# A change to a kernel

A Trainium2 kernel in Tile. Each change is traced through the code before it is run; then its result is given, and at the end why.

## The inputs

From the reference program:

~~~python
D_MODEL = 1024
BATCH = 1
SEQ = 512
DEPTH = 2
N_MIXERS = 2
N_POOL_LAYERS = (DEPTH + 1) // 2
N_ATTN_LAYERS = DEPTH // 2
ALPHA = (2.0 * DEPTH) ** 0.25
BETA = (8.0 * DEPTH) ** -0.25
LN_EPS = 1e-5
POOL_WINDOWS = (2, 4, 8, 16)
N_GROUPS = len(POOL_WINDOWS)
GROUP_W = D_MODEL // N_GROUPS
HEAD_DIM = 64
N_HEADS = D_MODEL // (2 * HEAD_DIM)
V_DIM = 2 * HEAD_DIM
D_ATTN = N_HEADS * V_DIM
Q_BLOCK = 128
NUM_BUCKETS = 32
MAX_EXACT = NUM_BUCKETS // 2
MAX_DISTANCE = 128
D_FF = ((int(math.ceil(8 * D_MODEL / 3)) + 255) // 256) * 256
kernel_name = "hybrid_pool_diffattn_deepnorm"
_drawn_inputs = setup_inputs
def setup_inputs(seed: int = 0) -> dict:
    key = jax.random.key(seed)
    ks = jax.random.split(key, 20)
    f32 = jnp.float32
    nrm = lambda k, s: jax.random.normal(k, s, f32)
    x = nrm(ks[0], (BATCH, SEQ, D_MODEL))
    pool_w = nrm(ks[1], (N_POOL_LAYERS, N_GROUPS, GROUP_W, GROUP_W)) * (GROUP_W ** -0.5) * BETA
    pool_scale = 1.0 + 0.02 * nrm(ks[2], (N_POOL_LAYERS, D_MODEL))
    w_qk = nrm(ks[3], (N_ATTN_LAYERS, D_MODEL, 2 * D_ATTN)) * (D_MODEL ** -0.5)
    w_v = nrm(ks[4], (N_ATTN_LAYERS, D_MODEL, D_ATTN)) * (D_MODEL ** -0.5) * BETA
    w_qkv = jnp.concatenate([w_qk, w_v], axis=-1)
    w_o = nrm(ks[5], (N_ATTN_LAYERS, D_ATTN, D_MODEL)) * (D_ATTN ** -0.5) * BETA
    lam_p = 0.1 * nrm(ks[6], (N_ATTN_LAYERS, 4, HEAD_DIM))
    subln_g = 1.0 + 0.02 * nrm(ks[7], (N_ATTN_LAYERS, V_DIM))
    rel_table = 0.5 * nrm(ks[8], (NUM_BUCKETS, N_HEADS))
    w_gate = nrm(ks[9], (DEPTH, D_MODEL, D_FF)) * (D_MODEL ** -0.5) * BETA
    w_up = nrm(ks[10], (DEPTH, D_MODEL, D_FF)) * (D_MODEL ** -0.5) * BETA
    w_down = nrm(ks[11], (DEPTH, D_FF, D_MODEL)) * (D_FF ** -0.5) * BETA
    ln_mix_g = 1.0 + 0.02 * nrm(ks[12], (DEPTH, D_MODEL))
    ln_mix_b = 0.02 * nrm(ks[13], (DEPTH, D_MODEL))
    ln_ffn_g = 1.0 + 0.02 * nrm(ks[14], (DEPTH, D_MODEL))
    ln_ffn_b = 0.02 * nrm(ks[15], (DEPTH, D_MODEL))
    return {"x": x, "pool_w": pool_w, "pool_scale": pool_scale, "w_qkv": w_qkv, "w_o": w_o,
            "lam_p": lam_p, "subln_g": subln_g, "rel_table": rel_table, "w_gate": w_gate,
            "w_up": w_up, "w_down": w_down, "ln_mix_g": ln_mix_g, "ln_mix_b": ln_mix_b,
            "ln_ffn_g": ln_ffn_g, "ln_ffn_b": ln_ffn_b}
def setup_inputs(seed=0):
    import zlib
    import numpy as np
    out = dict(_drawn_inputs(seed))
    spreads = {}
    factors = {'pool_scale': 8.0, 'subln_g': 8.0}
    for name, (base, spread) in spreads.items():
        noise = np.random.default_rng([zlib.crc32(name.encode()), seed]).standard_normal(out[name].shape)
        drawn = base * np.exp(spread * noise) if base else spread * noise
        out[name] = __import__('jax').numpy.asarray(drawn.astype(out[name].dtype))
    for name, factor in factors.items():
        out[name] = (out[name] * factor).astype(out[name].dtype)
    return out
~~~

## The kernel

This version passes the check below. Parts that the changes do not touch are left out, as marked.

~~~python
import math
from contextlib import ExitStack
import numpy as np
import concourse.bass as bass
import concourse.tile as tile
from concourse import mybir
from concourse._compat import with_exitstack
from concourse.masks import make_identity
F32 = mybir.dt.float32
F32R = mybir.dt.float32r
BF16 = mybir.dt.bfloat16
AF = mybir.ActivationFunctionType
ALU = mybir.AluOpType
P = 128
S = 512
D = 1024
# ... lines 17 to 19 left out
SB = S // P
FB = FF // P
# ... lines 22 to 24 left out
GW = D // 4
# ... lines 26 to 32 left out
LINE = 640
OFF = [0, 128, 384, 768]
AOFF = [896, 256, 640, 0]
AW = 1408
NSC = 1280
WARM = 6
WBUFS = 6
RAWS = 5
HALF = FB // 2
# ... lines 42 to 52 stand in the diff
    nc = tc.nc
    keep = ctx.enter_context(tc.tile_pool(name="keep", bufs=1))
    ps = ctx.enter_context(tc.tile_pool(name="ps", bufs=8, space=bass.MemoryType.PSUM))
    dram = ctx.enter_context(tc.tile_pool(name="dram", bufs=1, space=bass.MemoryType.DRAM))
    def bank(name):
        return ps.tile([P, 512], F32, tag="bank", name=name)
    xt = keep.tile([P, 2, 2, KB, 256], F32R, name="xt")
    def region(name):
        return keep.tile([P, 8192], F32R, tag="region", name=name)
    pooled = region("pooled").rearrange("p (i k t) -> p i k t", i=2, k=KB)
    ph, pl = pooled[:, 0], pooled[:, 1]
    def weight_pair(name):
        return tuple(
            keep.tile([P, 1024], F32R, tag=f"w{q}", name=f"{name}{q}", bufs=WBUFS) for q in "hl"
        )
    first_pair = weight_pair("pw0")
    res = keep.tile([P, SB, D], F32, name="res")
# ... lines 70 to 75 left out
    total = wall.shape[0] + EXTRA + SPARE
    shift = []
    sources = {}
    def fetch(upto):
        while fetched[0] < min(upto, total):
            c = fetched[0]
            raw = keep.tile([P, 1024], F32, tag="raw", name=f"raw{c}", bufs=RAWS)
            if c in sources and len(sources[c].shape) == 2:
                raws[c] = raw
                nc.sync.dma_start(out=raw, in_=sources[c])
            elif c in sources:
                src = sources[c]
                raws[c] = raw[:, : 512 * src.shape[1]]
                nc.sync.dma_start(out=raws[c].rearrange("p (j t) -> p j t", t=512), in_=src)
            else:
                raws[c] = raw
                nc.sync.dma_start(out=raw, in_=wall[c - sum(n for a, n in shift if c >= a)])
            fetched[0] += 1
    def split(dst_h, dst_l, src, scale=1.0, low=None):
        if scale != 1.0:
            nc.scalar.mul(dst_h, src, scale)
            nc.vector.scalar_tensor_tensor(
                dst_l, src, scale, dst_h.bitcast(F32), op0=ALU.mult, op1=ALU.subtract
# ... lines 99 to 102 left out
    def cast(upto):
# ... lines 104 to 109 left out
    def ready(upto, low=None):
# ... lines 111 to 121 left out
        nc.tensor.matmul(acc, ah, bh, start=start, stop=False)
        nc.tensor.matmul(acc, ah, bl, start=False, stop=False)
        nc.tensor.matmul(acc, al, bh, start=False, stop=stop)
# ... lines 125 to 142 left out
    def residual(s, d, acc, scale=ALPHA):
        z = res[:, s, d * 512 : (d + 1) * 512]
        nc.vector.scalar_tensor_tensor(z, z, scale, acc, op0=ALU.mult, op1=ALU.add)
# ... lines 146 to 162 left out
    def norm(n, s, done=None):
# ... lines 164 to 173 left out
        halves = [slice(d * 512, (d + 1) * 512) for d in range(2)]
# ... lines 175 to 183 left out
    def affine(n, s):
        z = res[:, s, :]
        gb = gbs[n]
        nc.vector.tensor_tensor(z, z, gb[:, 0, :], op=ALU.mult)
        nc.vector.tensor_tensor(z, z, gb[:, 1, :], op=ALU.add)
    turns = {}
    def turns_of(n, s):
        turns[n, s] = [bank(f"pt{n}_{s}_{i}") for i in range(2)]
        for kk in range(KB):
            nc.tensor.transpose(
                turns[n, s][kk // 4][:, kk % 4 * P : (kk % 4 + 1) * P],
                res[:, s, kk * P : (kk + 1) * P],
# ... lines 196 to 198 left out
    def save_quarters():
        t = keep.tile([P, 2, 4, 256], F32, tag="gb", name=f"saved{len(gbs)}")
        for i in range(2):
            saved[0, i] = t[:, i]
    def turned_half(n, s, i, pt, y=None):
        own = y is not None
        if (s // 2, i) in saved:
            y = saved[s // 2, i][:, :, s % 2 * P : s % 2 * P + P]
        elif not own:
            y = keep.tile([P, 4, P], F32, tag="y", name=f"y{n}_{s}_{i}", bufs=2)
        for k in range(4):
            kk = 4 * i + k
            src = pt[:, k * P : (k + 1) * P]
            g, b = (t[:, n, kk : kk + 1] for t in (gT, bT))
            if own:
                nc.vector.tensor_scalar(
                    y[:, k, :], src, scalar1=g, scalar2=b, op0=ALU.mult, op1=ALU.add
# ... lines 216 to 218 left out
        return y
    def split_turned(s, i, y):
        o = (s % 2) * P
        split(*(xt[:, s // 2, j, 4 * i : 4 * i + 4, o : o + P] for j in range(2)), y)
    def turned(n, s):
        for i, pt in enumerate(turns.pop((n, s))):
            split_turned(s, i, turned_half(n, s, i, pt))
    def turn(n, s):
        turns_of(n, s)
# ... lines 228 to 242 stand in the diff
            nc.gpsimd.dma_start(out=dst[:, c], in_=src[:, c], accum_op=ALU.add)
    def copy_in_dram(dst, src):
        nc.gpsimd.dma_start(out=dst, in_=src)
    def sums_of(b11, b12, b21, b22, t1, t3, t4, t2):
        for step in (
            ((copy_in_dram, t1, b11), (copy_in_dram, t3, b12)),
            ((add_in_dram, t1, b12), (add_in_dram, t3, b22)),
            ((copy_in_dram, t2, t1),),
            ((add_in_dram, t2, b22),),
            ((copy_in_dram, t4, t2),),
            ((add_in_dram, t4, b21),),
        ):
            for f, dst, src in step:
# ... lines 256 to 263 stand in the diff
        for i in range(0, len(chains), 2):
            for _ in zip(*chains[i : i + 2]):
                yield
    ctx.enter_context(tc.manual_schedule())
    with tc.tile_pool(name="pool", bufs=1) as pp:
        nc.scalar.preload_act_table_set("silu_and_others")
        scrow = pp.tile([1, D], F32, name="scrow")
        nc.scalar.dma_start(out=scrow, in_=pscale)
        d0 = pp.tile([16, 4, 16], F32, name="d0")
        nc.scalar.dma_start(out=d0, in_=first)
        for c in (slice(0, 512), slice(512, D)):
# ... lines 275 to 286 left out
        after = pp.tile([P, 144], F32, name="after")
# ... lines 288 to 306 left out
        for i, t in enumerate((lng, lnb)):
# ... lines 308 to 331 left out
        made = {(i, g): bank(f"pool{i}_{g}") for i in range(2) for g in range(4)}
# ... lines 333 to 362 left out
        def shares(half, s, source, a, b, o, first=False):
            for k in range(KB):
                g = k // 2
                c = (k % 2) * 256 + o
                mm(
# ... lines 368 to 372 left out
                    skip_group_check=True,
# ... lines 374 to 383 left out
        def mixed(s, *ds):
# ... lines 385 to 387 left out
            for g in [2 * d + i for d in ds for i in range(2)]:
                h, l = pw[g // 2]
                o = acc[g // 2][:, (g % 2) * GW : (g % 2 + 1) * GW]
                for k in range(2):
                    kk = 2 * g + k
                    c0 = (g % 2) * 512 + k * GW
# ... lines 394 to 459 left out
        second = pp.tile([P, 4, P], F32, name="second")
# ... lines 461 to 480 left out
        line = pp.tile([HEADS, LINE], F32, name="line")
# ... lines 482 to 489 left out
    ROWS = [slice(k, k + n) for k, n in PAIRS]
    def ffn(layer, late):
        n = 2 * layer + 1
        final = n == 2 * DEPTH - 1
        c0 = base[0]
        split_pairs = SPLIT[layer]
        early_sums = layer > 0
        c1 = c0 + 2 * FB + SPARE * layer
        w1 = c1 - (EXTRA + SPARE) * layer
        tt = nc.vector.tensor_tensor
        with tc.tile_pool(name=f"ffn{layer}", bufs=1) as fp:
            hid = fp.tile([P, FB, S], F32, name=f"hid{layer}")
            xs = region(f"xs{layer}").rearrange("p (m i k t) -> p m i k t", m=4, i=2, k=4)
            order = [k + j * HALF for k in range(HALF) for j in range(2)]
            tsum = tsums[layer]
            ssum = dram.tile([P, 2, 2, HALF, 256], F32, name=f"ssum{layer}")
            def block(i, b):
                if PAIRS[i][1] == 2:
                    return wall[w1 + 4 * i + b]
                return wall[w1 + 20 + b // 2][:, (b % 2) * 512 : (b % 2 + 1) * 512]
            items = [(p, i) for p in DOWN for i in range(len(PAIRS))]
            made, drops, prepared = {}, {}, [0, 0]
            fetched_items = [0]
            held = [fetched[0] - divided[0]]
            def fetch_item(j):
                p, i = items[j]
                w = 512 * PAIRS[i][1]
                t = keep.tile([P, 1024], F32, tag="raw", name=f"r{layer}_{j}", bufs=RAWS)[:, :w]
                src = {"P1": 0, "P2": 2, "Q3": 3}
                if p in src:
                    nc.sync.dma_start(out=t, in_=block(i, src[p]))
                else:
                    m = {"Q5": 0, "P6": 3, "P7": 1, "Q4": 2}[p]
                    nc.sync.dma_start(out=t, in_=tsum[m, i, :, :w])
                drops[j] = t
            def refill():
                while held[0] < RAWS:
                    if fetched[0] < c1:
                        fetch(fetched[0] + 1)
                    elif fetched_items[0] < len(items):
                        fetch_item(fetched_items[0])
                        fetched_items[0] += 1
# ... lines 532 to 547 stand in the diff
                    for w in (
                        "low 0, sum 1, cast 1, sum 4, cast 3, cast 4, low 1, sum 2, cast 2, low 3, "
                        "low 2, sum 6, cast 5, cast 6, low 4, low 5, low 6"
# ... lines 551 to 560 stand in the diff
                for d in pair if kind == "sum" else (c,):
                    uses[d] = (kind, j)
            halves = {j: parts[c0 + j] for j in range(divided[0] - c0)}
            finished = set(halves)
            while steps and steps[0][1] in finished:
                steps.pop(0)
            steps = [w for w in steps if w[1] not in finished]
            def advance(upto, strict=False):
                upto = min(upto, len(chunks))
                while not all(j in finished for j in range(upto)):
                    kind, j = steps.pop(1 if strict and steps[0][1] >= upto else 0)
                    c, pair = chunks[j]
                    refill()
                    t = raws[c]
                    if kind == "sum":
                        tt(t, raws[pair[0]], raws[pair[1]], op=ALU.add)
                    elif kind == "cast":
                        halves[j] = weight_pair(f"g{layer}_{j}")
                        nc.scalar.copy(halves[j][0], t)
                    else:
                        h, l = halves[j]
                        tt(l, t, h.bitcast(F32), op=ALU.subtract)
                        finished.add(j)
                    for d in set((c,) + pair):
                        if uses[d] == (kind, j):
                            raws.pop(d)
                            held[0] -= 1
            def ahead(upto):
                advance(upto)
                if upto > len(chunks):
                    prepare(upto - len(chunks), upto - len(chunks))
            def product(acc, j, lo, hi):
                h, l = halves[j]
                for k in range(KB):
                    mm3(
                        wide(acc, lo, hi),
                        (h[:, k * P : (k + 1) * P], l[:, k * P : (k + 1) * P]),
                        x_at(k, lo, hi),
                        k == 0,
                        k == KB - 1,
                    )
            def gated(f, pg, pu):
                sg = keep.tile([P, S], F32, tag="y", name=f"sg{layer}_{f}", bufs=2)
                nc.scalar.activation(sg, pg, AF.Silu)
                tt(hid[:, f, :], sg, pu, op=ALU.mult)
            def quarter(a, i, b):
                return xt[:, a, i, 4 * b : 4 * b + 4, :]
            def spare(row):
                return hid[:, row : row + 2, :].rearrange("p r (a t) -> p (r a) t", a=2)
            def sums_of_x():
                def high(m, t):
                    nc.scalar.copy(xs[:, m, 0], t)
                def low(m, t):
                    tt(xs[:, m, 1], t, xs[:, m, 0].bitcast(F32), op=ALU.subtract)
                if early_sums:
                    r0, r1, r2, r3 = (saved[a, i] for a in (1, 0) for i in range(2))
                    saved.clear()
                else:
                    r0, r1, r2, r3 = spare(4), spare(15), spare(6), spare(17)
                    for a, b, t in ((0, 0, r2), (0, 1, r3), (1, 0, r0), (1, 1, r1)):
                        tt(t, quarter(a, 0, b).bitcast(F32), quarter(a, 1, b).bitcast(F32), op=ALU.add)
                        if b:
# ... lines 623 to 641 stand in the diff
            rows_of = hid.rearrange("p (j k) t -> p j k t", j=2)
            def term_slice(k):
                return slice(k % 2 * 512, (k % 2 + 1) * 512)
            def load_terms(k):
                if k < HALF - 1:
                    c = w1 + 4 * (k // 2)
                    src = wall[c : c + 4][:, :, term_slice(k)].rearrange("(j r) p t -> p j r t", j=2)
                else:
                    src = wall[w1 + 20 : w1 + 22].rearrange("j p (r t) -> p j r t", r=2)
                if k % 2 == 0 and k < HALF - 1:
                    t = rows_of[:, :, 9:11, :]
                else:
                    t = keep.tile([P, 2, 2, 512], F32, tag="gb", name=f"b{layer}_{k}")
                for j in range(2):
                    nc.gpsimd.dma_start(out=t[:, j], in_=src[:, j])
                nc.gpsimd.dma_start(out=t[:, 0], in_=src[:, :, 1], accum_op=ALU.add)
                terms[k] = t
            def add_terms(k):
                if k < HALF - 1:
                    c = w1 + 4 * (k // 2)
                    src = wall[c : c + 4][:, :, term_slice(k)].rearrange("(j r) p t -> p j r t", j=2)
                else:
                    src = wall[w1 + 20 : w1 + 22].rearrange("j p (r t) -> p j r t", r=2)
                if k % 2 == 0 and k < HALF - 1:
                    t = rows_of[:, :, 9:11, :]
                else:
                    t = keep.tile([P, 2, 2, 512], F32, tag="gb", name=f"b{layer}_{k}")
# ... lines 669 to 671 left out
                yield
                q(out=t[:, 0], in_=src[:, :, 1], accum_op=ALU.add)
                q(out=t[:, 1, 0], in_=src[:, 0, 1], accum_op=ALU.add)
                yield
                q(out=t[:, 1, 0], in_=src[:, 1, 1], accum_op=ALU.add)
                yield
# ... lines 678 to 681 left out
                owed.append((dst[2], src[:, 1, 0]))
                yield
            owed = []
            def settle():
                for dst, src in owed:
                    nc.gpsimd.dma_start(out=dst, in_=src, accum_op=ALU.add)
# ... lines 688 to 708 left out
            behind = []
            def weight_sums():
                g = sum_terms(summed_rows[0])
                summed_rows[0] += 1
                next(g)
                behind.append(g)
            def sum_hidden(k):
                first, second = hid[:, k, :256], hid[:, k, 256:]
                a12, a22 = hid[:, k + HALF, :256], hid[:, k + HALF, 256:]
                u = fp.tile([P, 2, 256], F32, tag="u", name=f"u{layer}_{k}", bufs=1)
                v = fp.tile([P, 2, 2, 256], F32R, tag="v", name=f"v{layer}_{k}", bufs=2)
                tt(u[:, 0, :], first, second, op=ALU.subtract)
                tt(second, second, a22, op=ALU.subtract)
                tt(u[:, 1, :], a12, first, op=ALU.subtract)
                tt(u[:, 1, :], u[:, 1, :], second, op=ALU.add)
                yield
                nc.scalar.copy(v[:, :, 0, :], u)
                yield
                tt(v[:, :, 1, :], u, v[:, :, 0, :].bitcast(F32), op=ALU.subtract)
                yield
                nc.scalar.dma_start(out=ssum[:, :, :, k, :], in_=v.bitcast(F32))
            def catch_up():
                for g in list(behind):
                    if next(g, g) is g:
                        behind.remove(g)
            def split_item(j):
# ... lines 735 to 738 left out
                else:
                    h, l = (t[:, :w] for t in weight_pair(f"d{layer}_{j}"))
                split(h, l, drops.pop(j))
                made[j] = (h, l)
            def left(j):
# ... lines 744 to 746 left out
                t = xs[:, j // 2 % 4, :, o : o + m, :]
                if p in ("P7", "Q3"):
                    nc.gpsimd.dma_start(out=t.bitcast(F32), in_=ssum[:, 0 if p == "P7" else 1, :, r, :])
                else:
                    q = slice(r.start + HALF, r.stop + HALF)
                    src = {
                        "P1": hid[:, r, :256], "Q5": hid[:, r, 256:], "P6": hid[:, r, :256],
                        "P2": hid[:, q, :256], "Q4": hid[:, q, 256:],
                    }[p]
                    if p == "P6":
                        tt(src, hid[:, r, 256:], src, op=ALU.subtract)
                    split(t[:, 0], t[:, 1], src)
                made[j] += (t[:, 0], t[:, 1])
            def prepare(upto, lefts):
# ... lines 761 to 765 left out
                while prepared[1] < min(lefts, len(items)):
                    left(prepared[1])
                    prepared[1] += 1
            def plain(f):
                k = f // 2
                j = index[k] + 2 * (f % 2)
                a = (bank(f"g{layer}_{f}"), bank(f"u{layer}_{f}"))
                for i in range(2):
                    product(a[i], j + i, 0, S)
                    ahead(j + i + 5)
                    next(sums, None)
                    catch_up()
                gated(order[f], *a)
                if f % 2:
# ... lines 780 to 786 stand in the diff
                    "P2": [quarter(0, i, 1) for i in range(2)],
                    "Q4": [quarter(1, i, 1) for i in range(2)],
                }
                for m, p in enumerate(("Q5", "P6", "P7", "Q3")):
                    lefts[p] = [xs[:, m, i] for i in range(2)]
                rows = hid[:, k : k + HALF + 1 : HALF, :]
                first, second = rows[:, :, :256], rows[:, :, 256:]
# ... lines 794 to 806 stand in the diff
                        for kk in range(4):
                            c = slice((4 * f + kk) * P, (4 * f + kk + 1) * P)
                            for e, (w, x) in enumerate(((h, xh), (h, xl), (l, xh))):
                                nc.tensor.matmul(
                                    o, w[:, c], x[:, kk, :],
                                    start=p in ("P1", "Q5", "P2") and f + kk + e == 0,
                                    stop=p in ("Q4", "Q3", "P2") and (f, kk, e) == (1, 3, 2),
                                    skip_group_check=True,
                                )
                    acc = both(acc)
                    if p == "P1":
                        tiles[0] = tile_of(0)
                        nc.scalar.copy(both(tiles[0]), acc)
                    elif p == "Q5":
                        nc.scalar.copy(second, acc)
                    elif p == "P6":
                        nc.scalar.copy(first, acc)
                    elif p == "Q3":
                        tt(first, acc, first, op=ALU.subtract)
                    elif p == "P7":
                        tt(second, second, acc, op=ALU.subtract)
                    elif p == "P2":
                        tt(both(tiles[0]), acc, both(tiles[0]), op=ALU.add)
# ... lines 830 to 839 stand in the diff
                    if p == "P2":
                        nc.scalar.activation(tiles[0], tiles[0], AF.Silu)
                    elif p == "Q4":
                        tt(first, both(tiles[0]), first, op=ALU.mult)
# ... lines 844 to 900 stand in the diff
            load_gb(n - 1)
            while behind:
                catch_up()
            fetched[0] = divided[0] = c1 + FB
            def store(s, c):
                nc.sync.dma_start(out=out[s * P : (s + 1) * P, c], in_=res[:, s, c])
            def add_to(s, d, acc, scale=1.0, op=ALU.add):
                z = res[:, s, d * 512 : (d + 1) * 512]
                nc.vector.scalar_tensor_tensor(z, z, scale, acc, op0=ALU.mult, op1=op)
            def multiply(j, accs, which):
                p, i = items[j]
                wh, wl, h, l = made[j]
                first = p in ("P1", "Q5", "P2") and i == 0
                last = i == len(PAIRS) - 1
                m = PAIRS[i][1]
                for s in which:
                    for k in range(m):
                        r = slice(s * P, (s + 1) * P)
                        c = slice(k * 512, (k + 1) * 512)
                        for e, (x, y) in enumerate(((h, wh), (h, wl), (l, wh))):
                            nc.tensor.matmul(
                                accs[s], x[:, k, r], y[:, c],
                                start=first and k == 0 and e == 0,
                                stop=last and k == m - 1 and e == 2,
                                skip_group_check=True,
                            )
            def gained(s, d):
                c = slice(d * 512, (d + 1) * 512)
                tt(res[:, s, c], res[:, s, c], gbs[n - 1][:, 0, c], op=ALU.mult)
            def shifted(s, d):
                c = slice(d * 512, (d + 1) * 512)
                added = s < 2 or d == 1
                nc.vector.scalar_tensor_tensor(
                    res[:, s, c], gbs[n - 1][:, 1, c], ALPHA if added else 1.0, res[:, s, c],
                    op0=ALU.mult, op1=ALU.add,
                )
            gains = {
                ("P1", 1): [(0, 0)], ("P1", 3): [(1, 0)],
                ("Q5", 0): [(2, 1)], ("Q5", 1): [(3, 1)], ("P6", 3): [(0, 1)], ("P6", 4): [(1, 1)],
                ("P7", 3): [(2, 0)], ("P7", 4): [(3, 0)],
            }
            shifts = {
                ("Q3", 0): [(0, 1)], ("Q3", 1): [(1, 1)], ("Q3", 2): [(2, 1)], ("P7", 0): [(3, 1)],
                ("P7", 1): [(0, 0)], ("P7", 2): [(1, 0)], ("P7", 3): [(2, 0)], ("P7", 4): [(3, 0)],
            }
            tail = 5 if final else 3
            banks = {}
            done = store if final else None
            for p in DOWN:
                j0 = DOWN.index(p) * len(PAIRS)
                if p in ("P1", "Q5", "P2"):
                    banks[p] = [bank(f"{p}_{layer}_{s}") for s in range(2)]
                accs = banks[{"P1": "P1", "Q5": "Q5", "Q3": "Q5", "P2": "P2"}.get(p, "P1")]
# ... lines 954 to 1005 left out
    def attention(late):
        n = 2
        with tc.tile_pool(name="attn", bufs=1) as ap:
# ... lines 1009 to 1022 left out
            def scalars():
# ... lines 1024 to 1032 left out
                nc.vector.tensor_scalar(
                    nlam, le[:, 1:2], scalar1=le[:, 0:1], scalar2=-LAMBDA_INIT,
                    op0=ALU.subtract, op1=ALU.add,
                )
                nc.vector.tensor_scalar(
                    gcol, gcol, scalar1=1.0 - LAMBDA_INIT, scalar2=None, op0=ALU.mult
# ... lines 1039 to 1045 left out
            quads = {
                "P1": (0, 0), "Q3": (1, 1), "P2": (1, 0),
            }
            sums = {"Q5": 0, "P6": 1, "P7": 2, "Q4": 3}
            wsum = dram.tile([4, 3, P, 512], F32, name="wsum")
            def quad(r, d):
                return wall[cw + 3 * r : cw + 3 * r + 3][:, :, d * 512 : (d + 1) * 512]
            def outer_sums(h):
                for m, src, add in (
# ... lines 1055 to 1060 left out
                )[h]:
                    if add:
                        nc.gpsimd.dma_start(out=wsum[m], in_=src, accum_op=ALU.add)
# ... lines 1064 to 1067 left out
            for p in OUTER:
                if p == "P7":
                    places["plain"] = c
                    for h in (6, 7):
                        sources[c] = wall[cw + h].rearrange("p (j t) -> p j t", j=2)
                        c += 1
                places[p] = c
                q = wsum[sums[p]] if p in sums else quad(*quads[p])
                for a, b in ((0, 2), (2, 3)):
                    sources[c] = q[a:b].rearrange("j p t -> p j t")
# ... lines 1078 to 1086 stand in the diff
                c = where[0]
                where[0] += count
                return [weights(c + i) for i in range(count)]
            vs, vw, qk, soft, outs, mid, biases = {}, {}, {}, {}, {}, {}, {}
            started = {}
            def start_values(h, j):
                c, i = h // 2, h % 2
                if c not in vw:
                    vw[c] = take(2)
                if j == 0:
                    started[h] = bank(f"v{h}")
# ... lines 1098 to 1108 left out
            def values(h):
# ... lines 1110 to 1112 left out
                vh = ap.tile([P, 2, 256], F32R, tag="vh", name=f"vh{h}", bufs=3)
                vl = ap.tile([P, 2, 256], F32R, tag="vl", name=f"vl{h}", bufs=3)
# ... lines 1115 to 1119 left out
            def query(acc, w, lo, hi):
                wh, wl = w
                for k in range(KB):
                    mm3(
                        wide(acc, lo, hi),
                        (wh[:, k * P : (k + 1) * P], wl[:, k * P : (k + 1) * P]),
                        x_at(k, lo, hi),
# ... lines 1127 to 1151 left out
            def score_block(h, q):
                (qh, ql), (kh, kl) = qk[h, "q"], qk[h, "k"]
                mn, sm, _ = mid[h]
                w = (q + 1) * P
                wide = max(w, 256)
                accs = [bank(f"s{h}_{q}_{c}") for c in range(2)]
# ... lines 1158 to 1175 left out
            def combine(h, q):
                _, sm, w1 = mid[h]
# ... lines 1178 to 1244 left out
            def head_sums(j, rs):
                if not ysum:
                    ysum.append(keep.tile([P, 4, 2, 256], F32R, tag="gb", name="ysum"))
                tt = nc.vector.tensor_tensor
                t = keep.tile([P, 2, 256], F32, tag="y", name=f"hs{j}", bufs=2)
                first, second = kept[:, j, :256], kept[:, j, 256:]
# ... lines 1251 to 1295 left out
            sums = sums_ahead()
            load_gb(n - 1)
            load_bias(0)
            for h in range(HEADS):
# ... lines 1300 to 1316 left out
                next(sums, None)
                accs = [bank(f"{nm}{h}") for nm in "qk"]
                w = take(2)
                if h == 0:
                    query(accs[0], w[0], 0, 256)
                    late()
                    query(accs[1], w[1], 0, 256)
                ready(where[0] + 1)
                query(accs[0], w[0], 256 if h == 0 else 0, 512)
                split_query(h, "q", accs[0])
                if h > 0:
                    transposed(h - 1)
                query(accs[1], w[1], 256 if h == 0 else 0, 512)
                if h == 0:
                    split_query(h, "k", accs[1])
                    start_values(1, 0)
                ready(where[0] + (5 if h == HEADS - 1 else 2))
                if h > 0:
                    split_query(h, "k", accs[1])
                ready(where[0] + (6 if h == HEADS - 1 else 3))
                if h == HEADS - 1:
                    split_sums(0)
                if h > 0:
                    mix(h - 1)
# ... lines 1341 to 1346 stand in the diff
                combine(h, 1)
                score_block(h, 3)
                combine(h, 2)
            a = [bank(f"woA{s}") for s in range(2)]
            for s in range(2):
                outer("P1", s, a[s])
                z = res[:, s, :512]
                nc.vector.scalar_tensor_tensor(z, z, ALPHA, a[s], op0=ALU.mult, op1=ALU.add)
            combine(HEADS - 1, 3)
            last = HEADS - 1
            def added(s, d, acc, scale=1.0, op=ALU.add):
                z = res[:, s, d * 512 : (d + 1) * 512]
                nc.vector.scalar_tensor_tensor(z, z, scale, acc, op0=ALU.mult, op1=op)
            root(last - 1)
            c = [bank(f"woC{s}") for s in range(2)]
            for s in range(2):
                outer("Q5", s, c[s])
            ready(cw + 7)
            outer("P6", 0, a[0])
# ... lines 1366 to 1370 left out
            outer("P6", 1, a[1])
            scaled(last - 1)
            outer("Q3", 0, c[0])
            ready(cw + 9)
            for s in range(2):
                added(s, 1, a[s], ALPHA, ALU.subtract)
            ready(cw + 10)
            mix(last)
            outer("Q3", 1, c[1])
# ... lines 1380 to 1382 left out
            b = [bank(f"woB{s}") for s in range(2)]
            for s in range(2):
                outer("P2", s, b[s])
# ... lines 1386 to 1448 left out
def constants():
    i = np.arange(16)[:, None]
    t = np.arange(16)[None, :]
    first = np.zeros((16, 4, 16), np.float32)
# ... lines 1453 to 1461 left out
def layout(w):
# ... lines 1463 to 1468 left out
    def ffn(layer):
        g = cols(w["w_gate"][layer], P)
        u = cols(w["w_up"][layer], P)
        for k in range(HALF):
            f = [k, k + HALF]
            if k in SPLIT[layer]:
                halves = [m[f][:, :, h : h + 4] for m, h in ((g, 0), (u, 0), (u, 4), (g, 4))]
# ... lines 1476 to 1498 left out
def kernel(**inputs):
# ... lines 1500 to 1502 left out
    first, onehot = constants()
# ... lines 1504 to 1522 left out
    args = [
        nc.dram_tensor(n, a.shape, mybir.dt.from_np(a.dtype), kind="ExternalInput").ap()
        for n, a in arrays.items()
    ]
    args.append(nc.dram_tensor("out", (S, D), F32, kind="ExternalOutput").ap())
# ... lines 1528 to 1531 left out
~~~

## The check

Each version is built for the chip and then run in the instruction-level simulator with its race detector on. The run must end, and the outputs must be finite and agree with the reference within bounds. A version can fail by a data race, a semaphore race, a deadlock, NaN or inf, wrong values, a read of memory that it has not written, or a refusal by the build. The simulator fills memory that was never written with NaN and refuses most reads of bytes that still belong to an earlier tile. Tile gives a tile its slot at its first write; tiles of one tag take their slots in the order in which the code first writes them, while other ready work may be reordered; a deadlock over slots is found when the kernel is built. The race detector takes semaphore waits and drains, with what follows from them, as order. Queue order serves between TensorE's matmuls and transposes, except in the row-tile case below; on another engine it does not order a compute instruction's write after an earlier compute instruction's read, whatever the distance. It also counts as data races, when nothing orders them, two engines on one PSUM bank and 32-partition quadrant, reads included; two matmuls from different row tiles of one tiling mode into one bank and quadrant; and two Pool instructions in which different Q7 cores both read or both write the same 16 partitions, the cores being counted from each operand's start partition. A wait on an engine's compute instruction covers its earlier compute instructions. Most reads of SBUF or PSUM bytes last written under another tensor's name are refused, padding included.

## Change 1, to the kernel above

~~~diff
--- before.py
+++ after.py
@@ -42,11 +42,12 @@
 EXTRA = 8
 OUTER = ("P1", "Q5", "P6", "Q3", "P2", "P7", "Q4")
 DOWN = ("P1", "Q5", "P6", "Q3", "P7", "P2", "Q4")
-SPLIT = tuple(tuple(range(k, HALF)) for k in (2, 1))
-SPARE = 3
-AHEAD = 3
+SPLIT = tuple(tuple(range(k, HALF)) for k in (2, 0))
+SPARE = 9
+AHEAD = 2
 GATE = ("P1", "Q5", "P6", "Q3", "P7", "P2", "Q4")
-FIRST = ("P1", "P2", "P6", "Q5", "P7", "Q3", "Q4")
+FIRST = [(k, p) for k in range(3) for p in ("P1", "P2")]
+FIRST += [(k, p) for p in ("Q5", "P6", "P7", "Q3", "Q4") for k in range(3)]
 PAIRS = [(0, 2), (2, 2), (4, 2), (6, 2), (8, 2), (10, 1)]
 @with_exitstack
 def trunk(ctx, tc, x, wall, pscale, lam_p, subln, table, lng, lnb, first, onehot, out):
@@ -228,15 +229,14 @@
         turned(n, s)
     lines = dram.tile([HEADS, LINE], F32, name="lines")
     tsums = [dram.tile([4, len(PAIRS), P, 1024], F32, name=f"tsum{i}") for i in range(DEPTH)]
-    gsum = dram.tile([4, P, 1024], F32, name="gsum")
+    gsum = dram.tile([3, 4, P, 1024], F32, name="gsum")
     second_wall = wall.shape[0] - 3 * FB
-    def gate_blocks():
-        return [wall[second_wall + 4 + i] for i in range(4)]
-    def gate_piece(p):
-        b = gate_blocks()
-        return {
-            "P1": b[0], "P2": b[3], "Q3": b[2], "Q5": gsum[0], "P6": gsum[1], "P7": gsum[2], "Q4": gsum[3],
-        }[p]
+    def gate_blocks(k):
+        return [wall[second_wall + 4 * k + i] for i in range(4)]
+    def gate_piece(k, p):
+        b = gate_blocks(k)
+        made = {"Q5": 0, "P6": 1, "P7": 2, "Q4": 3}
+        return gsum[k, made[p]] if p in made else b[{"P1": 0, "P2": 3, "Q3": 2}[p]]
     def add_in_dram(dst, src):
         for j in range(2):
             c = slice(j * 512, (j + 1) * 512)
@@ -256,8 +256,10 @@
                 f(dst, src)
             yield
     def sums_ahead():
-        g11, g12, g22, g21 = gate_blocks()
-        chains = [sums_of(g11, g12, g21, g22, gsum[0], gsum[2], gsum[3], gsum[1])]
+        chains = []
+        for k in range(3):
+            g11, g12, g22, g21 = gate_blocks(k)
+            chains.append(sums_of(g11, g12, g21, g22, *(gsum[k, m] for m in (0, 2, 3, 1))))
         for i in range(AHEAD):
             c = wall.shape[0] - FB + 4 * i
             chains.append(sums_of(*(wall[c + j] for j in range(4)), *(tsums[1][m, i] for m in range(4))))
@@ -532,16 +534,26 @@
                     else:
                         return
                     held[0] += 1
-            chunks, index, steps = [], {}, []
+            chunks, index, place, steps = [], {}, {}, []
             def step(kind, j):
                 if kind == "cast" and steps and steps[-1][0] == "low":
                     steps.insert(len(steps) - 1, (kind, j))
                 else:
                     steps.append((kind, j))
-            for k in range(HALF):
+            def straight(c):
+                step("cast", len(chunks))
+                step("low", len(chunks))
+                chunks.append((c, ()))
+            if early_sums:
+                for j, w in enumerate(FIRST):
+                    place[w] = j
+                    straight(c0 + j)
+            for k in range(3 if early_sums else 0, HALF):
                 j0 = index[k] = len(chunks)
-                c = c0 + 4 * k + (SPARE if early_sums and k > 1 else 0)
-                if k in split_pairs and not (early_sums and k == 1):
+                c = c0 + 4 * k + (SPARE if early_sums else 0)
+                if k in split_pairs:
+                    for j, p in enumerate(GATE):
+                        place[k, p] = j0 + j
                     chunks += [(c, ()), (c, (c, c + 1)), (c, (c, c + 2)), (c + 2, ())]
                     chunks += [(c + 1, (c + 1, c + 2)), (c + 3, ()), (c, (c, c + 3))]
                     step("cast", j0)
@@ -551,10 +563,8 @@
                     ).split(", "):
                         steps.append((w[:-2], j0 + int(w[-1])))
                 else:
-                    for i in range(7 if k in split_pairs else 4):
-                        chunks.append((c + i, ()))
-                        step("cast", j0 + i)
-                        step("low", j0 + i)
+                    for i in range(4):
+                        straight(c + i)
             uses = {}
             for kind, j in steps:
                 c, pair = chunks[j]
@@ -623,19 +633,30 @@
                             yield
                 tt(r1, r0, r1, op=ALU.subtract)
                 high(0, r1)
+                if early_sums:
+                    yield
+                    low(0, r1)
                 tt(r0, r2, r0, op=ALU.subtract)
-                high(2, r0)
-                yield
+                if not early_sums:
+                    high(2, r0)
+                    yield
                 tt(r2, r1, r2, op=ALU.subtract)
                 high(1, r2)
-                low(0, r1)
+                if early_sums:
+                    high(2, r0)
+                else:
+                    low(0, r1)
                 yield
+                if early_sums:
+                    low(1, r2)
+                    yield
                 tt(r3, r3, r2, op=ALU.add)
                 high(3, r3)
                 low(2, r0)
                 yield
-                low(1, r2)
-                yield
+                if not early_sums:
+                    low(1, r2)
+                    yield
                 low(3, r3)
                 yield
             terms = {}
@@ -780,7 +801,7 @@
                     behind.append(sum_hidden(k))
             def strassen(k):
                 names = {"P1": "A", "P6": "A", "P7": "A", "Q4": "A", "Q5": "C", "Q3": "C", "P2": "B"}
-                order_of = FIRST if early_sums and k == 1 else GATE
+                first_pairs = early_sums and k < 3
                 banks, tiles = {}, {}
                 lefts = {
                     "P1": [quarter(0, i, 0) for i in range(2)],
@@ -794,13 +815,15 @@
                 def both(t):
                     return t.rearrange("p (f t) -> p f t", f=2)
                 def tile_of(i):
+                    if first_pairs and i == 0:
+                        return hid[:, (6, 7, 17)[k], :]
                     return keep.tile([P, S], F32, tag="y", name=f"sg{layer}_{k}_{i}", bufs=2)
                 def run(p):
-                    j = order_of.index(p)
+                    j = place[k, p]
                     if names[p] not in banks:
                         banks[names[p]] = bank(f"{names[p]}{layer}_{k}")
                     acc = banks[names[p]]
-                    h, l = halves[index[k] + j]
+                    h, l = halves[j]
                     xh, xl = lefts[p]
                     for f in range(2):
                         o = acc[:, f * 256 : (f + 1) * 256]
@@ -830,10 +853,10 @@
                     else:
                         g1 = tile_of(1)
                         nc.scalar.activation(both(g1), acc, AF.Silu)
-                    if order_of is GATE or p not in FIRST[:2]:
-                        ahead(index[k] + j + 6)
+                    if j >= early:
+                        ahead(j + 6)
                         catch_up()
-                        if early_sums:
+                        if early_sums and j > 10:
                             next(chain, None)
                     if not early_sums and k == split_pairs[0] and p == "P1":
                         weight_sums()
@@ -844,57 +867,53 @@
                         tt(second, both(g1), second, op=ALU.mult)
                         if not early_sums and k < HALF - 1:
                             weight_sums()
-                        behind.append(sum_hidden(k))
+                        if not first_pairs:
+                            behind.append(sum_hidden(k))
+                        elif k == 0:
+                            behind.append(w for i in range(3) for w in sum_hidden(i))
                 return run
-            early = 2 if early_sums else 3
+            early = 6 if early_sums else 3
+            sums = sums_of_x()
             if early_sums:
                 for i in range(2):
                     saved[1, i] = spare(4 + 11 * i)
-                run = strassen(1)
-            accs = [(bank(f"g{layer}_{f}"), bank(f"u{layer}_{f}")) for f in range(early)]
-            if early_sums:
                 chain = all_terms()
+                runs = [strassen(k) for k in range(3)]
+                for j, (k, p) in enumerate(FIRST):
+                    runs[k](p)
+                    if j < 2:
+                        advance(5 + j, True)
+                        late[0, j]()
+                    if j == 1:
+                        nc.scalar.preload_act_table_set("silu_and_others")
+                    if 2 <= j < early:
+                        advance(j + 3, True)
+                    if j in (3,4,5,8,10):
+                        next(sums)
             else:
+                accs = [(bank(f"g{layer}_{f}"), bank(f"u{layer}_{f}")) for f in range(early)]
                 load_terms(0)
                 load_terms(1)
-            sums = sums_of_x()
-            for lo in (0, 256):
-                for f in range(early):
-                    for i in range(2):
-                        product(accs[f][i], 2 * f + i, lo, lo + 256)
-                        if early_sums and not lo and not f and i:
-                            advance(5, True)
-                        if not lo and (f, i) in late:
-                            late[f, i]()
-                        if not lo and f + i:
-                            advance(6, True)
-                            if early_sums:
-                                if not f:
-                                    nc.scalar.preload_act_table_set("silu_and_others")
-                                elif i:
-                                    next(sums)
-                            else:
+                for lo in (0, 256):
+                    for f in range(early):
+                        for i in range(2):
+                            product(accs[f][i], 2 * f + i, lo, lo + 256)
+                            if not lo and (f, i) in late:
+                                late[f, i]()
+                            if not lo and f + i:
+                                advance(6, True)
                                 next(sums, None)
-                    if lo:
-                        advance(2 * f + (8 if early_sums else 6))
-                        gated(order[f], *accs[f])
-                        catch_up()
-                        next(sums, None)
-                        if not early_sums and f < 2:
-                            weight_sums()
-                        if f == 1:
-                            behind.append(sum_hidden(0))
-                if early_sums and not lo:
-                    for p in FIRST[:2]:
-                        run(p)
-                        next(sums, None)
-            if early_sums:
-                for p in FIRST[2:]:
-                    run(p)
-                    next(sums, None)
-            else:
+                        if lo:
+                            advance(2 * f + 6)
+                            gated(order[f], *accs[f])
+                            catch_up()
+                            next(sums, None)
+                            if f < 2:
+                                weight_sums()
+                            if f == 1:
+                                behind.append(sum_hidden(0))
                 plain(early)
-            for k in range(2, HALF):
+            for k in range(3 if early_sums else 2, HALF):
                 run = strassen(k)
                 for p in GATE:
                     run(p)
@@ -1078,9 +1097,8 @@
                     c += 1
             assert c == cw + HEADS + EXTRA
             shift.append((c, EXTRA))
-            c += 4
-            for p in FIRST:
-                sources[c] = gate_piece(p)
+            for k, p in FIRST:
+                sources[c] = gate_piece(k, p)
                 c += 1
             shift.append((c, SPARE))
             def take(count):
@@ -1341,6 +1359,7 @@
                 next(sums, None)
                 start_scores(h)
                 score_block(h, 0)
+                next(sums, None)
                 score_block(h, 1)
                 combine(h, 0)
                 score_block(h, 2)
~~~

### Trace

1. Hunks in order.
 - Constants: `SPLIT[1]` starts at 0, `SPARE` 3→9, `AHEAD` 3→2, `FIRST` becomes 21 pairs (k, p).
 - `gsum` grows to `[3, 4, P, 1024]`; `gate_blocks`/`gate_piece` take k.
 - `sums_ahead`: 3 gate chains plus 2 down chains.
 - ffn chunk list: `place`, `straight`, and `FIRST` ahead of k = 3.
 - `sums_of_x`: steps reordered for layer 1.
 - `strassen`: `place` replaces `order_of`; the P1 tile sits in hid rows 6, 7, 17.
 - `run`: gates on `j >= early` and `j > 10`; a joined `sum_hidden` generator.
 - Start of layer 1: plain products replaced by the FIRST loop; layer 0 keeps its loop.
 - Attention: sources from `FIRST`, and one more `next(sums, None)` per head.

2. Indices. D_FF is 2816, so FB = 22, HALF = 11. Layer 1 takes 21 + 8·4 = 53 chunks, and `c1 = c0 + 2 * FB + SPARE * layer` gives 44 + 9 = 53. The first straight wall chunk is cw+HEADS+EXTRA+21, and fetch subtracts 8 + 9, giving cw+HEADS+12: block k = 3. For k = 3, `c0 + 4 * k + SPARE` is c0 + 21. The layout reads `if k in SPLIT[layer]`, so k = 0 now has the quartered order g11, u-first, u-second, g-second that `gate_blocks(k)` names. Counts agree.

3. Is gsum written before it is fetched? Chains pair as (0,1), (2,3), (4): 6 yields each, 18 in all. The head loop shows `next(sums, None)` twice more besides the added one's neighbour, that is, one before `accs`, one before `start_scores`, one after `score_block(h, 0)`: 24 calls over 8 heads. All 18 run before the outer products. Pieces c0..c0+5 are P1/P2 from the wall; c0+6 is the first gsum read, far behind the outer chunks. The reads follow the writes in traced order, so Tile orders them. The expression `(gsum[k, m] for m in ...)` is unpacked at once, so k is not bound late. The t-order (0, 2, 3, 1) and the names Q5:0, P6:1, P7:2, Q4:3 match the old pieces.

4. Steps and weight slots. `straight` calls `step` with `len(chunks)` before appending, so the index is right; the order is cast0, cast1, low0, cast2, low1. Strict `advance(5, True)` meets cast5 at the head and pops low4 at position 1. Trips: j = 0 advances to 5, j = 1 to 6, j = 2..5 to 5, 6, 7, 8. At j = 5, chunks 6 and 7 take the slots of 0 and 1, already used. At j = 6, `ahead(12)` may also cast chunk 12, which takes the slot of chunk 6, whose matmuls were just issued. At j in general the cast of j+6 takes the slot of j. With WBUFS = 6 no cast waits on a later matmul. The advance now also precedes `late[0, 0]`; it holds at most five new pairs, but the bodies of the late functions are left out.

5. Left operands. The first six entries read `quarter(0, i, 0)` and `quarter(0, i, 1)`, tokens 0..255, which the old `product(..., lo=0)` also needed. `late[0, 0]` and `late[0, 1]` run at j = 0, 1, before any matmul reads a quarter of half 1 (Q4, j = 18). The old test was `(f, i) in late`; whether another key exists lies in left-out lines.

6. sums_of_x for layer 1 has five yields; the calls come at j = 3, 4, 5, 8, 10.
 - j = 3: r1 made, high 0. j = 4: low 0, r0, r2, high 1, high 2. j = 5: low 1. j = 8: r3, high 3, low 2. j = 10: low 3.
 - Readers: Q5 (m = 0) from j = 6, P6 (m = 1) from 9, P7 (m = 2) from 12, Q3 (m = 3) from 15. Each half is written first, and no source is changed before its low: r1, r2 and r0 stay fixed after their high.
 `saved.clear()` comes at j = 3, after the late calls that test `saved`.

7. Do the new hid rows collide? The saved quarters are rows 4, 5, 15, 16. The P1 tiles are rows 6, 7, 17. Results for k = 0..2 are rows 0, 1, 2, 11, 12, 13. Rows 9, 10, 20, 21 serve `rows_of[:, :, 9:11, :]`. All are disjoint. Row 6/17 is next written by strassen(6), row 7 by strassen(7), long after Q4 of k = 0..2 read them. Every tile is written by P1 before P2 adds. No conflict.

8. Order P1, P2, Q5, P6, P7, Q3, Q4. P7 needs `second` from Q5; Q3 needs `first` from P6; A accumulates P1, P6, P7, Q4, as in the sequence GATE. Each (k, name) has its own bank, and only its first matmul has start, so the second half of the columns finds clear bits and overwrites; the Trainium skill's PSUM page allows this for disjoint columns. Live banks: A0–A2 with transient B's, then C0–C2: six. With the turning banks at the start (up to four plus A0, B0) the count stays within eight.

9. Silu before the preload? P2 of k = 0 runs `AF.Silu` at j = 1, before `preload_act_table_set`. The Trainium skill's ScalarE page says the back end puts a table load before every activation that needs one, so the preload is a matter of time. The suspicion closes on that, short of an unseen builder rule.

10. `behind.append(w for i in range(3) for w in sum_hidden(i))` at j = 18, after that run's catch_up. j = 19 takes the first step for row 0, j = 20 the second; k = 3 P1 the third, and at Q5 the DMA of row 0 and the first step of row 1, whose Q4 was j = 19. Row 2 is later still. Seven calls in k = 3 bring nine steps; k = 4 P1 finishes the generator before the step of row 3, so the single `u` slot is never held out of order.

11. all_terms. With AHEAD = 2, rows 4..10 remain (seven against five), if its left-out body starts from AHEAD. `next(chain, None)` gets 10 calls for j = 11..20 and 56 for k = 3..10: 66. `add_terms` shows four yields a row, so about 28 are needed at most. The even rows 4, 6, 8 in hid rows 9, 10, 20, 21 must be finished before Q5 of k = 9, which comes after 53 calls: enough for the printed yields. The gb tile is first taken at j ≥ 11, after low 3 at j = 10 frees the saved quarters. At the end nine items are fetched, up to Q5 of pair 2 (rows 4 and 5), already summed.

12. Layer 0 keeps its products, `index[1]` for `plain(3)`, and `place[k, p]` for k ≥ 2; in the sums the branches repeat the old order.

13. Weighing: no printed line fails. The riskiest new access is hid row 6/7/17 as the P1 tile, closed by the disjoint rows and by strassen(6) coming later; next is the gsum read, closed by 24 calls against 18 yields. The remaining doubt lies in left-out lines: all_terms and the late functions. A pass is forecast.

Verdict before the run: it passes the check (chance of passing: 81 in 100).

### Result

The version passed the check.

## Why change 1 passed

A near version deadlocked:

~~~text
DeadlockException: Deadlock detected!
Tile u1_1_7391 (needed by I-7393, InstTensorTensor from kernel.py::741) is waiting for a slot of tag 'u' of pool 'ffn1' (bufs=1); all of that tag's slots are held by u1_0_7348.
Tile raw136_7463 (needed by I-7464, InstDMACopy from kernel.py::93) is waiting for a slot of tag 'raw' of pool 'keep' (bufs=5); all of that tag's slots are held by raw129_7102, raw132_7208, raw133_7241, raw134_7316, raw135_7426.
If the tiles on a line above must be live at the same time, raise bufs= for their tag or give some of them another tag.
  line 1627, in kernel: with tile.TileContext(nc) as tc:
~~~

From that version to this one (the hunks that bear on the fault; 2 others are left out):

~~~diff
--- before.py
+++ after.py
@@ -868,90 +868,10 @@
                         if not early_sums and k < HALF - 1:
                             weight_sums()
-                        behind.append(sum_hidden(k))
+                        if not first_pairs:
+                            behind.append(sum_hidden(k))
+                        elif k == 0:
+                            behind.append(w for i in range(3) for w in sum_hidden(i))
                 return run
             early = 6 if early_sums else 3
-            def plain(f):
-                k = f // 2
-                j = index[k] + 2 * (f % 2)
-                a = (bank(f"g{layer}_{f}"), bank(f"u{layer}_{f}"))
-                for i in range(2):
-                    product(a[i], j + i, 0, S)
-                    ahead(j + i + 5)
-                    next(sums, None)
-                    catch_up()
-                gated(order[f], *a)
-                if f % 2:
-                    behind.append(sum_hidden(k))
-            def strassen(k):
-                names = {"P1": "A", "P6": "A", "P7": "A", "Q4": "A", "Q5": "C", "Q3": "C", "P2": "B"}
-                first_pairs = early_sums and k < 3
-                banks, tiles = {}, {}
-                lefts = {
-                    "P1": [quarter(0, i, 0) for i in range(2)],
-                    "P2": [quarter(0, i, 1) for i in range(2)],
-                    "Q4": [quarter(1, i, 1) for i in range(2)],
-                }
-                for m, p in enumerate(("Q5", "P6", "P7", "Q3")):
-                    lefts[p] = [xs[:, m, i] for i in range(2)]
-                rows = hid[:, k : k + HALF + 1 : HALF, :]
-                first, second = rows[:, :, :256], rows[:, :, 256:]
-                def both(t):
-                    return t.rearrange("p (f t) -> p f t", f=2)
-                def tile_of(i):
-                    if first_pairs and i == 0:
-                        return hid[:, (6, 7, 17)[k], :]
-                    return keep.tile([P, S], F32, tag="y", name=f"sg{layer}_{k}_{i}", bufs=2)
-                def run(p):
-                    j = place[k, p]
-                    if names[p] not in banks:
-                        banks[names[p]] = bank(f"{names[p]}{layer}_{k}")
-                    acc = banks[names[p]]
-                    h, l = halves[j]
-                    xh, xl = lefts[p]
-                    for f in range(2):
-                        o = acc[:, f * 256 : (f + 1) * 256]
-                        for kk in range(4):
-                            c = slice((4 * f + kk) * P, (4 * f + kk + 1) * P)
-                            for e, (w, x) in enumerate(((h, xh), (h, xl), (l, xh))):
-                                nc.tensor.matmul(
-                                    o, w[:, c], x[:, kk, :],
-                                    start=p in ("P1", "Q5", "P2") and f + kk + e == 0,
-                                    stop=p in ("Q4", "Q3", "P2") and (f, kk, e) == (1, 3, 2),
-                                    skip_group_check=True,
-                                )
-                    acc = both(acc)
-                    if p == "P1":
-                        tiles[0] = tile_of(0)
-                        nc.scalar.copy(both(tiles[0]), acc)
-                    elif p == "Q5":
-                        nc.scalar.copy(second, acc)
-                    elif p == "P6":
-                        nc.scalar.copy(first, acc)
-                    elif p == "Q3":
-                        tt(first, acc, first, op=ALU.subtract)
-                    elif p == "P7":
-                        tt(second, second, acc, op=ALU.subtract)
-                    elif p == "P2":
-                        tt(both(tiles[0]), acc, both(tiles[0]), op=ALU.add)
-                    else:
-                        g1 = tile_of(1)
-                        nc.scalar.activation(both(g1), acc, AF.Silu)
-                    if j >= early:
-                        ahead(j + 6)
-                        catch_up()
-                        if early_sums:
-                            next(chain, None)
-                    if not early_sums and k == split_pairs[0] and p == "P1":
-                        weight_sums()
-                    if p == "P2":
-                        nc.scalar.activation(tiles[0], tiles[0], AF.Silu)
-                    elif p == "Q4":
-                        tt(first, both(tiles[0]), first, op=ALU.mult)
-                        tt(second, both(g1), second, op=ALU.mult)
-                        if not early_sums and k < HALF - 1:
-                            weight_sums()
-                        behind.append(sum_hidden(k))
-                return run
-            early = 2 if early_sums else 3
             sums = sums_of_x()
             if early_sums:
~~~

The change lets three block rows finish back to back: the Q4 runs of k = 0, 1, 2 are j = 18, 19, 20. Each row owes a `sum_hidden`, whose `u` has `bufs=1`, is written in the first segment and is read last in the third, by `tt(v[:, :, 1, :], u, ...)`. `catch_up` advances every generator in `behind` once per call.

The near version appended one generator per row. At j = 20 that gives row 0 its second segment and row 1 its first, so the write of `u1_1` is traced before the last read of `u1_0`. The message shows exactly this: `u1_1_7391` waits for tag 'u', held by `u1_0_7348`. The rule, from the code's `bufs=1` and the message, is that a slot is freed only after its tile's last access, and this access stood behind the waiting instruction. The `raw136_7463` line likely follows, since VectorE work behind it could not free the raw slots.

Here `behind.append(w for i in range(3) for w in sum_hidden(i))` runs the rows in series: row 1's first write comes in the call after row 0's third segment, and the joined generator ends at P1 of k = 4 before row 3 starts. In the kernel before the change, seven runs from one Q4 to the next, each with a `catch_up`, kept later rows apart. Nothing was built from the near version, so no chip is concerned.

The trace in hindsight. The forecast was right. Step 10 decided it: it follows the joined generator and closes the single `u` slot, the very fault of the near version, though step 13 ranks the hid rows as the riskiest access instead.

Two details of step 4 are false. The first is "At j = 5, chunks 6 and 7 take the slots of 0 and 1". The call at j = 4 is `advance(7, True)`, which already finishes chunk 6; only chunk 7 comes at j = 5. The slots were free either way.

The second is the general rule with "no cast waits on a later matmul", which holds only for the straight chunks. At j = 17, `ahead(23)` must reach "low 1" of block 3 and so pops "cast 1", "cast 3" and "cast 4" first. Chunks 18 to 22, 24 and 25 are then seven `h` tiles for six slots, and the cast of chunk 25 waits for the matmuls of j = 18. That wait does no harm, because those matmuls need nothing that stands behind the cast.

Step 11 guessed the start row and yields of `all_terms`, and steps 5 and 8 rested on left-out `late` bodies and turning banks. The pass settles these for the check, as it does the preload order in step 9.

To carry over. When a reordering makes several blocks finish close together, check whether their deferred generators now interleave over a tag with one slot, by listing for each `catch_up` call which tile is first written and which is last read.
